# A change to a kernel

A Trainium2 kernel in raw Bass. Each change is traced through the code before it is run; then its result is given, and at the end why.

## The inputs

From the reference program:

~~~python
D_MODEL = 2048
BATCH = 1
SEQ = 512
DEPTH = 2
CHUNK = 64
Q_BLOCK = 2 * CHUNK
N_A = (DEPTH + 1) // 2
N_B = DEPTH - N_A
D_RNN = 5 * D_MODEL // 4
LRU_BLOCKS = 10
LRU_BW = D_RNN // LRU_BLOCKS
CONV_W = 4
LRU_C = 8.0
N_HEADS = 16
HEAD_DIM = 128
D_ATTN = N_HEADS * HEAD_DIM
EPS = 1e-6
kernel_name = "hawk_stickbreak_yoco_trunk"
_drawn_inputs = setup_inputs
def setup_inputs(seed: int = 0) -> dict:
    key = jax.random.key(seed)
    ks = jax.random.split(key, 20)
    def nrm(k, shape, scale):
        return jax.random.normal(k, shape, jnp.float32) * scale
    x = nrm(ks[0], (BATCH, SEQ, D_MODEL), 1.0)
    a_norm = 1.0 + nrm(ks[1], (N_A, D_MODEL), 0.01)
    a_w_in = nrm(ks[2], (N_A, D_MODEL, 2 * D_RNN), D_MODEL ** -0.5)
    a_conv_w = nrm(ks[3], (N_A, CONV_W, D_RNN), CONV_W ** -0.5)
    a_conv_b = nrm(ks[4], (N_A, D_RNN), 0.01)
    a_w_r = nrm(ks[5], (N_A, LRU_BLOCKS, LRU_BW, LRU_BW), LRU_BW ** -0.5)
    a_b_r = nrm(ks[6], (N_A, D_RNN), 0.01)
    a_w_i = nrm(ks[7], (N_A, LRU_BLOCKS, LRU_BW, LRU_BW), LRU_BW ** -0.5)
    a_b_i = nrm(ks[8], (N_A, D_RNN), 0.01)
    u = jax.random.uniform(ks[9], (N_A, D_RNN), jnp.float32, minval=0.9, maxval=0.999)
    a_root = u ** (1.0 / LRU_C)
    a_lambda = jnp.log(a_root) - jnp.log1p(-a_root)
    a_w_out = nrm(ks[10], (N_A, D_RNN, D_MODEL), D_RNN ** -0.5)
    kv_norm = 1.0 + nrm(ks[11], (D_MODEL,), 0.01)
    w_kv = nrm(ks[12], (D_MODEL, 2 * D_ATTN), D_MODEL ** -0.5)
    b_norm = 1.0 + nrm(ks[13], (N_B, D_MODEL), 0.01)
    b_w_in = nrm(ks[14], (N_B, D_MODEL, 2 * D_ATTN), D_MODEL ** -0.5)
    b_w_out = nrm(ks[15], (N_B, D_ATTN, D_MODEL), D_ATTN ** -0.5)
    final_norm = 1.0 + nrm(ks[16], (D_MODEL,), 0.01)
    return {
        "x": x, "a_norm": a_norm, "a_w_in": a_w_in, "a_conv_w": a_conv_w,
        "a_conv_b": a_conv_b, "a_w_r": a_w_r, "a_b_r": a_b_r, "a_w_i": a_w_i,
        "a_b_i": a_b_i, "a_lambda": a_lambda, "a_w_out": a_w_out,
        "kv_norm": kv_norm, "w_kv": w_kv, "b_norm": b_norm, "b_w_in": b_w_in,
        "b_w_out": b_w_out, "final_norm": final_norm,
    }
def setup_inputs(seed=0):
    import zlib
    import numpy as np
    out = dict(_drawn_inputs(seed))
    spreads = {}
    factors = {'a_norm': 8.0,
     'a_b_r': 8.0,
     'a_b_i': 8.0,
     'kv_norm': 8.0,
     'b_norm': 8.0,
     'final_norm': 5.808}
    for name, (base, spread) in spreads.items():
        noise = np.random.default_rng([zlib.crc32(name.encode()), seed]).standard_normal(out[name].shape)
        drawn = base * np.exp(spread * noise) if base else spread * noise
        out[name] = __import__('jax').numpy.asarray(drawn.astype(out[name].dtype))
    for name, factor in factors.items():
        out[name] = (out[name] * factor).astype(out[name].dtype)
    return out
~~~

## The kernel

This version passes the check below. Parts that the changes do not touch are left out, as marked.

~~~python
from contextlib import ExitStack
from itertools import count
import concourse.bass as bass
from concourse import mybir
F32 = mybir.dt.float32
F32R = mybir.dt.float32r
ACT = mybir.ActivationFunctionType
ALU = mybir.AluOpType
AX = mybir.AxisListType
P = 128
S = 512
D = 2048
# ... lines 13 to 15 left out
TT = S // P
HEADS = 16
PAIRS = HEADS // 2
# ... lines 19 to 26 left out
N1, N2, N3 = 36, 20, 16
# ... lines 28 to 31 left out
U4 = U3 + N3 * PAIRS
# ... lines 33 to 47 left out
VG, VP = 4, KD // 2
V_GROUPS = 2
OG = 2
NO = 7 * VP
VOPS = VG * NO
OOPS = OG * NO
# ... lines 54 to 101 left out
def out_operand(q):
    g, o = divmod(q, NO)
    late = 2 * VP - 1
    if q in (1, 2):
        return operand(3 - q)
    if late <= o < late + OUT_LAST:
        return operand(q + 1)
    if o == late + OUT_LAST:
        return operand(g * NO + late)
    if g == OG - 1 and o >= 4 * VP:
        return g, (o - 4 * VP) % VP, ("p2", "p4", "p3")[(o - 4 * VP) // VP]
    return operand(q)
OUT_OPERAND = {out_operand(q): q for q in range(OOPS)}
OUT_RING = OOPS - VP
OB_IN = {12: 0, 13: 1, 14: 2, 15: 3, 17: 4, 19: 5, 21: 6}
OY_IN = {23: 0, 25: 1, 30: 2, 33: 3, 36: 4, 39: 5, 42: 6}
X1T_IN = {27: (2, 1), 29: (3, 1), 37: (2, 0), 38: (3, 0), 40: (0, 1), 41: (1, 1), 50: (0, 0), 52: (1, 0),
          58: (2, 3), 60: (3, 3), 62: (2, 2), 64: (3, 2), 66: (0, 3), 68: (1, 3), 70: (0, 2), 72: (1, 2)}
X1T_GROUP = {27: 0, 29: 0, 37: 1, 38: 1, 40: 1, 41: 1, 50: 2, 52: 2}
U_AT = 2 * VP + AHEAD_V + 3
U_ADD = {31: 0, 32: 1, 41: 2, 42: 3, 45: 4, 47: 5}
GAIN_IN = {76: 0, 80: 1}
LOG1P_TERMS = (1 / 17, 1 / 15, 1 / 13, 1 / 11, 1 / 9, 1 / 7, 1 / 5, 1 / 3)
def build(nc, x, a_norm, a_w_in, a_conv_w, a_conv_b, a_w_r, a_b_r, a_w_i, a_b_i, a_lambda, a_w_out,
          kv_norm, w_kv, b_norm, b_w_in, b_w_out, final_norm, out):
    with ExitStack() as ctx:
        def sb(name, shape, dt=F32, scope=ctx):
            return scope.enter_context(nc.sbuf_tensor(name, shape, dt))
        def gap(name, size, scope=ctx):
# ... lines 131 to 139 left out
        ss = sb("ss", [P, TT])
# ... lines 141 to 143 left out
        ss5 = sb("ss5", [P, TT, 5])
# ... lines 145 to 152 left out
        with ExitStack() as memo:
            or_lo = sb("or_lo", [P, PAIRS, 5, 256], F32R, memo)
            or_hi03 = sb("or_hi03", [P, 4, 5, 256], F32R, memo)
        with ExitStack() as memo:
            or_raw = sb("or_raw", [P, PAIRS, 5, 256], F32, memo)
# ... lines 158 to 200 left out
        with ExitStack() as mem34:
# ... lines 202 to 231 left out
            with ExitStack() as mem4:
                x2 = sb("x2", [P, TT, D], F32, mem4)
# ... lines 234 to 236 left out
        junk = rb
        ib = xbp[:, :, 3:3 + S]
        ps = [ctx.enter_context(nc.psum_tensor(f"ps{b}", [P, S], F32)) for b in range(8)]
# ... lines 240 to 246 left out
        w_used = sem("w_used")
# ... lines 248 to 342 left out
        o_out = sem("o_out")
        ob_in = [sem(f"ob_in{n}") for n in range(2)]
# ... lines 345 to 354 left out
        u_added = sem("u_added")
# ... lines 356 to 359 left out
        c12o_ready = sem("c12o_ready")
        last_done = sem("last_done")
        gained = sem("gained")
        x2_sq = sem("x2_sq")
# ... lines 364 to 399 left out
        def rb_of(half):
            one = rb[:, 256 * half:256 * half + 256].rearrange("p (s n) -> p s n", s=1)
# ... lines 402 to 412 left out
        def out_weights(q):
            if q >= OUT_RING:
                which, a = divmod(2 * (q - OUT_RING), PAIRS)
                return tuple(m[:, which, a:a + 2, :].rearrange("p a c -> p (a c)") for m in (oa_hi, oa_lo))
            slot = q % VRING
            return ((w_hi[:, slot, :], w_lo[:, slot, :]) if slot < RING else
                    (pw_hi[:, slot - RING, :], pw_lo[:, slot - RING, :]))
        def out_raw(i):
            return or_raw[:, i, :, :] if i < PAIRS - 1 else ost[:, 1, 0:5, :]
        def or_hi(i):
            return or_hi03[:, i, :, :] if i < 4 else or_hi47[:, i - 4, :, :]
        x1t_scratch = nc.dram_tensor("x1t_scratch", (S, D), F32).ap()
        o_scratch = nc.dram_tensor("o_scratch", (PAIRS, P, 5 * 256), F32).ap()
        wt_scratch = nc.dram_tensor("wt_scratch", (4, OG, VP * P, 512), F32).ap()
        t_scratch = nc.dram_tensor("t_scratch", (4, VG, VP * P, 512), F32).ap()
        k_scratch = nc.dram_tensor("k_scratch", (D, S), F32).ap()
# ... lines 429 to 431 left out
        def _(sp):
            def load(src, j, first, u):
# ... lines 434 to 436 left out
                if src.shape[0] == 2 * P:
                    dst = dst.rearrange("p (k c) -> p k c", k=2)
                    src = src.rearrange("(k p) c -> p k c", p=P)
# ... lines 440 to 472 left out
            def blocks_in(it, c):
# ... lines 474 to 476 left out
                for n, (odd, half) in enumerate(((0, 0), (0, 1), (1, 1), (1, 0))):
                    row, col = P * (2 * (c // 2) + odd), D + 1024 * (c % 2) + 512 * half
                    src = rows[at(it, 1), row:row + P, col:col + 512].rearrange("n r c -> (n r) c")
# ... lines 480 to 529 left out
            for it in range(B2):
                for j in range(N2):
# ... lines 532 to 534 left out
                    step = N2 * it + j
# ... lines 536 to 544 left out
            def block_store(g, n):
# ... lines 546 to 552 left out
                src = v_f[:, t, 512 * h:512 * h + 512]
# ... lines 554 to 560 left out
            def operand_load(q):
# ... lines 562 to 572 left out
                if name in ("p1", "p2", "p3"):
                    odd, half = {"p1": (0, 0), "p2": (1, 0), "p3": (1, 1)}[name]
                    row, col = P * (2 * i + odd), (D + 1024 * g if g < V_GROUPS else 1024 * (g - V_GROUPS)) + 512 * half
                    src = w_kv[row:row + P, col:col + 512]
                else:
                    if g == VG - 1:
                        sp.wait_ge(t_out[K_SET[VP + i]], 64 * VP + 64 * (K_NTH[VP + i] + 1))
                    src = t_scratch[{"p5": T1, "p6": T2, "p7": T3, "p4": T4}[name]][g][P * i:P * i + P, :]
# ... lines 581 to 594 left out
            def wb_load(p, g):
# ... lines 596 to 598 left out
                for n, (odd, half) in enumerate(((0, 0), (0, 1), (1, 1), (1, 0))):
                    src = rows[at(p, 1), P * odd:P * odd + P, 1024 * g + 512 * half:1024 * g + 512 * half + 512]
# ... lines 601 to 611 left out
            def k_load(p):
                if not isinstance(p, int) or p:
                    sp.wait_ge(z_ready, p * 6)
                src = k_scratch.rearrange("(n m p) c -> n p m c", m=2, p=P)[at(p, 1), :, :, :]
# ... lines 616 to 656 left out
            def out_load(q):
# ... lines 658 to 663 left out
                if name in ("p1", "p2", "p3"):
                    odd, half = {"p1": (0, 0), "p2": (1, 0), "p3": (1, 1)}[name]
                    row, col = P * (2 * i + odd), 1024 * g + 512 * half
                    src = b_w_out[0, row:row + P, col:col + 512]
                else:
# ... lines 669 to 672 left out
                    src = wt_scratch[{"p5": T1, "p6": T2, "p7": T3, "p4": T4}[name]][g][P * i:P * i + P, :]
# ... lines 674 to 694 left out
        def _(pe):
            def product(dst, a_hi, a_lo, b_hi, b_lo, start, stop, check=True):
                for n, (a, b) in enumerate(((a_hi, b_hi), (a_hi, b_lo), (a_lo, b_hi))):
                    mm = pe.matmul(dst, a, b, start=start and n == 0, stop=stop and n == 2,
                                   skip_group_check=not check)
                return mm
            def unit_t(j, u, bank, m_hi, m_lo, k0, k_end, part=(0, 1)):
                pe.wait_ge(lo_ready, u + 1)
                s = j % RING
                for kk in part:
                    for m in range(2):
                        c = 256 * kk + P * m
                        mm = product(ps[bank + m][:, :], w_hi[:, s, c:c + P], w_lo[:, s, c:c + P],
# ... lines 708 to 714 left out
            def turn_x(k0):
                if k0 in X_CHUNKS:
                    pe.wait_ge(x_in[X_CHUNKS.index(k0)], 16)
                for k in (k0, k0 + 1):
                    if k >= 4:
                        pe.wait_ge(x_lo_ready, k - 3)
                    for t in range(TT):
                        mm = pe.transpose(ps[4 + k % 4][:, P * t:P * t + P], xraw[:, t, P * k:P * k + P],
# ... lines 723 to 771 left out
            def turn_x1(it, b, wait=None):
                for m in range(2):
# ... lines 774 to 776 left out
                    for t in range(TT):
                        mm = pe.transpose(ps[2 + 4 * b + m][:, P * t:P * t + P], x1[:, m, P * t:P * t + P], ident[:, :])
# ... lines 779 to 799 left out
            def value_product(q):
# ... lines 801 to 826 left out
                hi_w, lo_w = v_weights(q)
                first_i = i == 0 and name in ("p1", "p6", "p7", "p5")
                if g >= V_GROUPS:
# ... lines 830 to 835 left out
                    for t in range(2):
                        for s in range(2):
                            c = 256 * t + P * s
                            mm = product(ps[banks[t]][:, 256 * s:256 * s + 256], hi_w[:, c:c + P], lo_w[:, c:c + P],
# ... lines 840 to 842 left out
                for t in range(2):
# ... lines 844 to 850 left out
                    mm = product(ps[banks[t]][:, :], left[0], left[1], hi_w, lo_w,
                                 first_i, i == VP - 1, check=False)
                mm.then_inc(op_used, 1)
            def token_sums():
                pe.wait_ge(acc_step, 2 + KD)
                pe.wait_ge(p6_taken, 2)
                for t in range(TT):
                    mm = pe.matmul(ps[0][:, t:t + 1], acc[:, P * t:P * t + P], ones[:, 0:1],
# ... lines 859 to 871 left out
            def scores(it, half, h):
# ... lines 873 to 876 left out
                for i in I_ORDER:
                    bank, c = Z_AT[i]
                    n = P * (i + 1)
                    mm = product(ps[bank][:, c:c + n], q_hi[:, h, P * i:P * i + P], q_lo[:, h, P * i:P * i + P],
# ... lines 881 to 883 left out
            def turn_weights(it, half, h):
                pe.wait_ge(wgt_ready, it * 16 + (8 * half + 4 * h + 4))
                for k in (0, 1, 3, 2):
                    bank, c = WT_AT[k]
                    for i in range(k, TT):
                        mm = pe.transpose(ps[bank][:, c + P * (i - k):c + P * (i - k) + P],
# ... lines 890 to 892 left out
            def values(it, half, h):
# ... lines 894 to 897 left out
                for k in range(TT):
                    a, n = WT_OFF[k], S - P * k
                    mm = product(ps[7][:, P * k:S], v_hi[:, k, P * h:P * h + P], v_lo[:, k, P * h:P * h + P],
# ... lines 901 to 926 left out
            O_PART = {"p7": 0, "p5": 1, "p2": 2, "p4": 3, "p3": 4}
            O_BANK = {"p1": (0, 1), "p2": (0, 1), "p6": (2, 3), "p7": (4, 5), "p4": (4, 5), "p5": (6, 7), "p3": (6, 7)}
            def out_product(q):
# ... lines 930 to 944 left out
                if i == 0:
# ... lines 946 to 949 left out
                    if name == "p5":
                        pe.wait_ge(o_f, 2 * PAIRS)
                        if g:
                            pe.wait_ge(c12o_ready, 2 * g)
# ... lines 954 to 960 left out
                hi_w, lo_w = out_weights(q)
                for t in range(2):
# ... lines 963 to 965 left out
                    else:
                        part = O_PART[name]
                        left = or_hi(i)[:, part, P * t:P * t + P], or_lo[:, i, part, P * t:P * t + P]
                    mm = product(ps[O_BANK[name][t]][:, :], left[0], left[1], hi_w, lo_w,
                                 i == 0 and name in ("p1", "p6", "p7", "p5"), i == VP - 1, check=False)
                mm.then_inc(po_used, 1)
            def last_products(t):
                for q in range(OUT_RING, OOPS):
                    g, i, name = out_operand(q)
                    if t == 0:
                        if i == 0:
                            pe.wait_ge(c22o_ready, 2 * g + 2)
                        pe.wait_ge(po_lo, q + 1)
                    hi_w, lo_w = out_weights(q)
                    part = O_PART[name]
                    mm = product(ps[O_BANK[name][t]][:, :], or_hi(i)[:, part, P * t:P * t + P],
                                 or_lo[:, i, part, P * t:P * t + P], hi_w, lo_w, False, i == VP - 1, check=False)
                mm.then_inc(last_done, 1)
            def two_products(k):
                out_product(2 * k)
                out_product(2 * k + 1)
            pair_rest(B3 - 1, 0, lambda j: proj3(B3 - 1, 1, j))
            pair_rest(B3 - 1, 1, two_products)
            for q in range(2 * TURN, OUT_RING):
                out_product(q)
            for t in range(2):
                last_products(t)
        @block.scalar
        def _(act):
            def split_hi(phase, j, slot):
                col = gain_column(phase, j)
                if col is None:
                    nc.scalar.activation(w_hi[:, slot, :], stage[:, slot, :], ACT.Copy).then_inc(hi_ready, 1)
                    return
                nc.scalar.activation(w_hi[:, slot, 0:256], stage[:, slot, 0:256], ACT.Identity,
# ... lines 1001 to 1003 left out
            def hi(phase, j, u):
                act.wait_ge(stage_full[u % RING], 16 * (u // RING + 1))
                if u >= RING:
                    act.wait_ge(w_used, u - RING + 1)
                split_hi(phase, j, u % RING)
            def hi_at(phase, n, base, it, last, q):
# ... lines 1010 to 1013 left out
                act.wait_ge(w_used, it * n + (base + off - RING + 1))
# ... lines 1015 to 1023 left out
            for j in range(8):
# ... lines 1025 to 1032 left out
                if j >= 1:
                    c = (j - 1) // 2
                    for t in (0, 1) if j % 2 else (2, 3):
                        xs = xraw[:, t, 512 * c:512 * c + 512]
                        nc.scalar.activation(xs, xs, ACT.Square, accum_out=ss5[:, t, c:c + 1]).then_inc(ss_ready, 1)
# ... lines 1038 to 1041 left out
            def work1(it, pos):
# ... lines 1043 to 1052 left out
                if pos in range(18, 26) or pos in range(36, 44):
# ... lines 1054 to 1056 left out
                    if rel == 0:
                        act.wait_ge(w_used, it * N1 + (U1 + 18 * b + 18))
# ... lines 1059 to 1140 left out
            def scale(t, h):
                one = v_f[:, t, 512 * h:512 * h + 512]
# ... lines 1143 to 1232 left out
            def out_hi(it, half, h):
# ... lines 1234 to 1237 left out
                else:
                    act.wait_ge(o_out, it * 32 + (16 * half + 16))
# ... lines 1240 to 1264 left out
            def out_step(q):
                act.wait_ge(op_full[q % VRING], 16 * (len(V_USES[q % VRING]) + q // VRING + 1))
                if q < RING:
                    act.wait_ge(w_used, U4 - RING + q + 1)
                elif q >= OUT_RING:
                    act.wait_ge(po_used, max(OUT_OPERAND[OG - 1, VP - 1, n] for n in ("p1", "p6")) + 1)
                elif q >= VRING:
                    act.wait_ge(po_used, q - VRING + 1)
                nc.scalar.activation(out_weights(q)[0], out_staged(q), ACT.Copy).then_inc(po_hi, 1)
                for at, parts, ready in ((OB_AT, slice(0, 2), ob_hi), (OY_AT, slice(2, 5), oy_hi)):
                    if q in at:
# ... lines 1276 to 1278 left out
                        elif at is OB_AT:
                            act.wait_ge(ob_in[i // 3 if i < 6 else 1], (48, 64)[i // 3 if i < 6 else 1])
# ... lines 1281 to 1284 left out
                        nc.scalar.copy(or_hi(i)[:, parts, :], out_raw(i)[:, parts, :]).then_inc(ready, 1)
                g, o = divmod(q, NO)
                if o == U_AT - 1:
# ... lines 1288 to 1290 left out
                    else:
                        act.wait_ge(u_added, 6 * g)
                        act.wait_ge(c12o_ready, 2 * g)
# ... lines 1294 to 1298 left out
                if g and o == AHEAD_V + 2:
                    squares(c11o_ready, g - 1, 0, 2 * (g - 1))
                    squares(c21o_ready, g - 1, 2, 2 * (g - 1))
                if g and o == AHEAD_V + 5:
                    squares(c12o_ready, g - 1, 0, 2 * (g - 1) + 1)
                if q == OUT_RING - 1:
                    squares(c11o_ready, g, 0, 2 * g)
                bulk_load(q)
            def bulk_load(q):
                if q + VRING == min(OB_IN):
                    act.wait_ge(w_used, U4)
                    act.wait_ge(o_out, 32 + 16 * (PAIRS - 1))
                for place, parts, landed in ((OB_IN, slice(0, 2), lambda p: ob_in[p // 3 if p < 6 else 1]),
                                             (OY_IN, slice(2, 5), lambda p: oy_in[p // 2 if p < 6 else 2])):
                    if q + VRING in place:
                        p = place[q + VRING]
                        src = o_scratch[p].rearrange("p (a c) -> p a c", c=256)
                        act.dma_start(or_raw[:, p, parts, :], src[:, parts, :]).then_inc(landed(p), 16)
                if q + VRING == min(X1T_IN):
                    act.wait_ge(s2o_lo, PAIRS)
                if q + VRING in X1T_IN:
                    t, c = X1T_IN[q + VRING]
                    act.dma_start(x2[:, t, 512 * c:512 * c + 512],
                                 x1t_scratch[P * t:P * t + P, 512 * c:512 * c + 512]
                                 ).then_inc(x1t_in[X1T_GROUP.get(q + VRING, 3)], 16)
# ... lines 1324 to 1329 left out
            squared = count()
            def square(ready, g, t, first, c):
                act.wait_ge(ready, 2 * g + t - first + 1)
                n = next(squared)
                if n:
                    act.wait_ge(x2_sq, n)
                nc.scalar.activation(junk[:, :], x2[:, t, 512 * c:512 * c + 512], ACT.Square,
                                     accum_out=ss5[:, t, c:c + 1]).then_inc(x2_sq, 1)
            def squares(ready, g, first, c):
                for t in (first, first + 1):
                    square(ready, g, t, first, c)
            def body3(it, last):
                for half in range(2):
                    end = last and half == 1
                    for q in range(N3):
                        if q == N3 - 1 and not end:
                            query_hi(it * 2 + (half + 1))
                        if not end or q + AHEAD < N3:
                            hi_at(3, 2 * N3, U3, it, last, N3 * half + q)
                        elif q == N3 - 1:
                            sum_out_hi(it, half)
                            for n in out_steps(q):
                                out_step(n)
                        else:
                            for n in out_steps(q):
                                out_step(n)
                        if q == N3 - 3 and not end:
                            key_hi(it * 2 + (half + 1))
                        if not (end and q == N3 - 1):
                            work3(it, half, q + LOOK)
            with act.Fori(0, B3 - 1) as it:
                body3(it, False)
            body3(B3 - 1, True)
            for q in range(out_steps(N3 - 1)[-1] + 1, OOPS):
                out_step(q)
            g = OG - 1
            squares(c21o_ready, g, 2, 2 * g)
            def root_of(nth, one):
                act.wait_ge(sqrt_in, nth)
                nc.scalar.activation(small[:, 1, one], small[:, 1, one], ACT.Sqrt).then_inc(sqrt_out, 1)
            def scale(nth, t):
                act.wait_ge(rs_ready, nth)
                act.wait_ge(gained, 4)
                nc.scalar.activation(x2[:, t, 0:D // 2], x2[:, t, 0:D // 2], ACT.Identity,
                                     scale=rs_tok[:, t:t + 1]).then_inc(scaled_a, 1)
            root_of(3, slice(2, 4))
            scale(3, 2)
            scale(3, 3)
            square(c12o_ready, g, 0, 0, 2 * g + 1)
            root_of(4, slice(0, 1))
            scale(4, 0)
            square(c12o_ready, g, 1, 0, 2 * g + 1)
            root_of(5, slice(1, 2))
            scale(5, 1)
        @block.vector
        def _(dve):
            own = [0]
            def link(ins):
                own[0] += 1
                ins.then_inc(dve_small, 1)
                dve.wait_ge(dve_small, own[0])
            def lo(phase, j, slot, u):
                dve.wait_ge(hi_ready, u + 1)
                col = gain_column(phase, j)
                if col is None:
                    nc.vector.tensor_tensor(w_lo[:, slot, :], stage[:, slot, :], f(w_hi[:, slot, :]),
                                            ALU.subtract).then_inc(lo_ready, 1)
                    return
                nc.vector.scalar_tensor_tensor(w_lo[:, slot, 0:256], stage[:, slot, 0:256], cT[:, col:col + 1],
                                               f(w_hi[:, slot, 0:256]), ALU.mult, ALU.subtract)
                nc.vector.scalar_tensor_tensor(w_lo[:, slot, 256:512], stage[:, slot, 256:512],
                                               cT[:, col + 1:col + 2], f(w_hi[:, slot, 256:512]),
                                               ALU.mult, ALU.subtract).then_inc(lo_ready, 1)
# ... lines 1403 to 1405 left out
            def rsqrt(total, mean, root, tmp, dst, nth, meanwhile=None):
                link(nc.vector.tensor_scalar(mean, total, 1.0 / D, EPS, ALU.mult, ALU.add))
# ... lines 1408 to 1410 left out
                dve.wait_ge(sqrt_out, nth)
                link(nc.vector.tensor_tensor(tmp, root, root, ALU.mult))
                link(nc.vector.tensor_tensor(tmp, tmp, mean, ALU.mult))
                link(nc.vector.tensor_scalar(tmp, tmp, -0.5, 1.5, ALU.mult, ALU.add))
                nc.vector.tensor_tensor(dst, root, tmp, ALU.mult).then_inc(rs_ready, 1)
                dve.wait_ge(rs_ready, nth)
# ... lines 1417 to 1420 left out
            def take_rb(nth, bank):
                dve.wait_ge(rs_spread, nth)
                nc.vector.tensor_copy(rb[:, :], bank[:, :]).then_inc(rb_ready, 1)
                dve.wait_ge(rb_ready, nth)
            def x_parts(a, b):
                for k in range(a, b):
                    dve.wait_ge(x_hi_ready, k + 1)
                    nc.vector.tensor_tensor(x_lo[:, k, :], ps[4 + k % 4][:, :], f(x_hi[:, k, :]),
                                            ALU.subtract).then_inc(x_lo_ready, 1)
            def table(piece, nth):
                c, n = piece
                dve.wait_ge(rows_turned, nth)
# ... lines 1433 to 1437 left out
            for j in range(8):
# ... lines 1439 to 1441 left out
                if j == 3:
# ... lines 1443 to 1446 left out
                    nc.vector.scalar_tensor_tensor(absl, mx, 2.0, lm, ALU.mult, ALU.add).then_inc(lam_exp, 1)
# ... lines 1448 to 1470 left out
            def work1(it, pos):
                for b in range(2):
# ... lines 1473 to 1479 left out
                    if rel in (9, 10):
                        for tap in (0, 1) if rel == 9 else (2, 3):
                            for m in range(2):
                                wc = cT[:, bass.ds(t0 + (C_CONV + KR * tap + m), 1)]
                                src = xbp[:, m, tap:tap + S]
# ... lines 1485 to 1489 left out
                                else:
                                    dve.wait_ge(conv_step, it * 16 + (8 * b + 2 * tap - 1 + m))
                                    ins = nc.vector.scalar_tensor_tensor(xc[:, m, :], src, wc, xc[:, m, :],
# ... lines 1493 to 1528 left out
            def block_sum(it, c, n):
# ... lines 1530 to 1532 left out
                if n == 0:
                    dve.wait_ge(b_in[c % 2], it * 128 + (64 * (c // 2) + 64))
                    ins = nc.vector.tensor_tensor(b12, b11, b12, ALU.subtract)
                elif n == 1:
                    ins = nc.vector.tensor_scalar(b22, b22, odd, None, ALU.mult)
                else:
# ... lines 1539 to 1541 left out
                    ins = nc.vector.scalar_tensor_tensor(out, left, gain, right, ALU.mult, op)
# ... lines 1543 to 1555 left out
            def work2(it, pos):
                for b in range(2):
                    if pos == 10 * b + 10:
                        dve.wait_ge(w_used, it * N2 + (U2 + 10 * b + 10) + (1 if it == 0 and b == 0 else 0))
                        dve.wait_ge(acc_step, it * 4 + (2 * b + 2))
                        for part in range(2):
                            for m in range(2):
                                tile = bass.ds(it * 4 + (2 * b + m), 1)
                                if part == 0:
                                    sums = ps[4 * b + m][:, :].rearrange("p (a n) -> p a n", a=1)
                                    ins = nc.vector.tensor_tensor(x1[:, m:m + 1, :], sums,
                                                                  f(x_hi[:, tile, :]), ALU.add)
                                else:
                                    dve.wait_ge(res_step, it * 8 + (4 * b + m + 1))
                                    ins = nc.vector.tensor_tensor(x1[:, m:m + 1, :], x1[:, m:m + 1, :],
# ... lines 1571 to 1578 left out
            def operand_lo(q):
                g, i, name = operand(q)
                hi_w, lo_w = v_weights(q)
                dve.wait_ge(op_hi, q + 1)
                if name in ("p1", "p2", "p3", "p5"):
                    odd = name in ("p2", "p3")
                    ins = nc.vector.scalar_tensor_tensor(lo_w, v_staged(q), kv_gain(2 * i + odd), f(hi_w),
                                                         ALU.mult, ALU.subtract)
                else:
                    ins = nc.vector.tensor_tensor(lo_w, v_staged(q), f(hi_w), ALU.subtract)
# ... lines 1589 to 1617 left out
            def make_c12(g):
                dve.wait_ge(op_used, OPERAND[g, VP - 1, "p3"] + 1)
                for t in range(2):
                    nc.vector.tensor_tensor(v_f[:, t, 512:1024], u2[:, t, :], ps[6 + t][:, :],
                                            ALU.subtract).then_inc(c12_ready, 1)
# ... lines 1623 to 1650 left out
            def key_sum(m, n):
                even, odd = kv_gain(2 * (m % VP)), kv_gain(2 * (m % VP) + 1)
                b11, b12, b22, b21 = (key_block(m, e) for e in range(4))
                if n == 0:
                    dve.wait_ge(b_in[K_SET[m]], 64 * VP + 64 * (K_NTH[m] + 1))
                    ins = nc.vector.tensor_tensor(b12, b11, b12, ALU.subtract)
                elif n == 1:
                    ins = nc.vector.tensor_scalar(b22, b22, odd, None, ALU.mult)
                else:
# ... lines 1660 to 1662 left out
                    ins = nc.vector.scalar_tensor_tensor(out, left, gain, right, ALU.mult, op)
# ... lines 1664 to 1726 left out
            def turned_lo(it, half, h):
                for n, (bank, a, w) in enumerate(BANK_COLS):
                    dve.wait_ge(wt_hi_ready, it * 12 + (6 * half + 3 * h + n + 1))
                    nc.vector.tensor_tensor(wt_lo[:, a:a + w], ps[bank][:, 0:w], f(wt_hi[:, a:a + w]),
                                            ALU.subtract).then_inc(wt_lo_ready, 1)
# ... lines 1732 to 1735 left out
            def out_sums(it, half, pos):
                p = it * 2 + half
                one = bass.ds(p, 1)
                a11, a21, a12, a22 = (kf[:, h:h + 1, c:c + 256] for h in range(2) for c in (0, 256))
                s3_o, s1_o, s4_o, s2_o = (ost[:, half, n:n + 1, :] for n in (0, 1, 4, 5))
                if pos == 20:
                    dve.wait_ge(o_hi_ready, p + 1)
                    nc.vector.tensor_tensor(oa_lo[:, 1, one, :], a11, f(oa_hi[:, 1, one, :]),
                                            ALU.subtract).then_inc(o_lo_ready, 1)
                if pos == 22:
                    dve.wait_ge(o_f, p * 2 + 2)
                    dve.wait_ge(o_out, p * 16 + 16)
                    nc.vector.tensor_tensor(s1_o, a21, a22, ALU.add).then_inc(so_step, 1)
                    dve.wait_ge(so_step, p * 2 + 1)
                    nc.vector.tensor_tensor(s2_o, s1_o, a11, ALU.subtract).then_inc(s2o_raw, 1)
                    nc.vector.tensor_tensor(s3_o, a21, a11, ALU.subtract).then_inc(so_step, 1)
                if pos == 23:
# ... lines 1753 to 1755 left out
                    nc.vector.tensor_tensor(s4_o, s2_o, a12, ALU.subtract).then_inc(o_lo_ready, 1)
                    dve.wait_ge(s2o_hi, p + 1)
                    nc.vector.tensor_tensor(oa_lo[:, 0, one, :], s2_o, f(oa_hi[:, 0, one, :]),
                                            ALU.subtract).then_inc(s2o_lo, 1)
            def take_gate(it, half):
                dve.wait_ge(w_used, it * (2 * N3) + (U3 + N3 * half + 16))
# ... lines 1762 to 1764 left out
            def work3(it, half, pos):
                if pos == 12:
                    dve.wait_ge(v_hi_ready, it * 2 + (half + 1))
                    nc.vector.tensor_tensor(v_lo[:, :, :], f(v_lo[:, :, :]), f(v_hi[:, :, :]),
                                            ALU.subtract).then_inc(v_lo_ready, 1)
# ... lines 1770 to 1784 left out
            def weight_sum(it, half, n):
# ... lines 1786 to 1788 left out
                out, left, right, op = ((b12, b11, b12, ALU.subtract), (b22, b22, b12, ALU.add),
                                        (b11, b11, b22, ALU.subtract), (b21, b21, b22, ALU.subtract))[n]
# ... lines 1791 to 1795 left out
            def out_step(q):
                hi_w, lo_w = out_weights(q)
                dve.wait_ge(po_hi, q + 1)
                nc.vector.tensor_tensor(lo_w, out_staged(q), f(hi_w), ALU.subtract).then_inc(po_lo, 1)
                for at, parts, high, ready in ((OB_AT, slice(0, 2), ob_hi, ob_lo), (OY_AT, slice(2, 5), oy_hi, oy_lo)):
                    if q in at:
                        i = at[q]
                        dve.wait_ge(high, i + 1)
                        nc.vector.tensor_tensor(or_lo[:, i, parts, :], out_raw(i)[:, parts, :],
                                                f(or_hi(i)[:, parts, :]), ALU.subtract).then_inc(ready, 1)
                g, o = divmod(q, NO)
                if o == U_AT:
                    for t in range(2):
                        dve.wait_ge(p6o_taken, 2 * g + t + 1)
                        nc.vector.tensor_tensor(uo[:, t, :], uo[:, t, :], ps[t][:, :], ALU.add).then_inc(uo_ready, 1)
                for e, (t, h) in enumerate(((2, 1), (3, 1), (2, 0), (3, 0), (0, 1), (1, 1))):
                    if U_ADD.get(o) == e:
                        if g:
                            dve.wait_ge(x1t_in[3], 16 * 8)
                        else:
                            dve.wait_ge(x1t_in[0 if e < 2 else 1], 32 if e < 2 else 64)
                        dve.wait_ge(uo_ready, 2 * g + t % 2 + 1)
                        piece(lambda x: nc.vector.tensor_tensor(x, x, uo[:, t % 2, :], ALU.add), g, t, h, u_added)
                if o == 4 * VP + AHEAD_V - 1:
                    dve.wait_ge(po_used, OUT_OPERAND[g, VP - 1, "p7"] + 1)
                    for t in (2, 3):
                        dve.wait_ge(u_added, 6 * g + t - 1)
                        piece(lambda x: nc.vector.tensor_tensor(x, x, ps[2 + t][:, :], ALU.add), g, t, 1, p7o_added)
                if o == 4 * VP + AHEAD_V:
                    dve.wait_ge(po_used, OUT_OPERAND[g, VP - 1, "p5"] + 1)
                    for t in (2, 3):
                        dve.wait_ge(p7o_added, 2 * g + t - 1)
                        piece(lambda x: nc.vector.tensor_tensor(x, x, ps[4 + t][:, :], ALU.subtract), g, t, 1,
# ... lines 1829 to 1834 left out
                if g and o == AHEAD_V:
                    make_c12(g - 1, 0)
                    make_c12(g - 1, 1)
                if g and o in GAIN_AT:
                    t, c = GAIN_AT[o]
                    if o == min(GAIN_AT):
                        dve.wait_ge(g_fin_in, 32)
                        dve.wait_ge(x2_sq, 8)
                    x = x2[:, t, 512 * c:512 * c + 512]
                    nc.vector.tensor_tensor(x, x, g_fin[:, 512 * c:512 * c + 512], ALU.mult)
                if q == OUT_RING - VP + AHEAD_V:
                    make_c11(g)
                for e, (t, c) in enumerate(((2, 3), (3, 3), (0, 2), (1, 2))):
                    if q == OOPS - 4 + e:
                        dve.wait_ge(x2_sq, 10 if c == 3 else 12)
                        x = x2[:, t, 512 * c:512 * c + 512]
                        nc.vector.tensor_tensor(x, x, g_fin[:, 512 * c:512 * c + 512], ALU.mult).then_inc(gained, 1)
            GAIN_AT = {2 * VP + 12 + 2 * n: (n % 4, n // 4) for n in range(8)}
            def piece(op, g, t, h, ready):
                c = 1024 * g + 512 * h
                op(x2[:, t, c:c + 512]).then_inc(ready, 1)
            def make_c11(g):
                dve.wait_ge(po_used, OUT_OPERAND[g, VP - 1, "p2"] + 1)
                for t in range(2):
                    piece(lambda x: nc.vector.tensor_tensor(x, x, ps[t][:, :], ALU.add), g, t, 0, c11o_ready)
            def make_c21(g):
                dve.wait_ge(po_used, OUT_OPERAND[g, VP - 1, "p4"] + 1)
                for t in (2, 3):
                    dve.wait_ge(u_added, 6 * g + t + 1)
                    piece(lambda x: nc.vector.tensor_tensor(x, x, ps[2 + t][:, :], ALU.add), g, t, 0, c21o_ready)
            def make_c12(g, t):
                if g < OG - 1:
                    dve.wait_ge(po_used, OUT_OPERAND[g, VP - 1, "p3"] + 1)
                else:
                    dve.wait_ge(last_done, t + 1)
                dve.wait_ge(u_added, 6 * g + t + 5)
                piece(lambda x: nc.vector.tensor_tensor(x, x, ps[6 + t][:, :], ALU.subtract), g, t, 1, c12o_ready)
            def body3(it, last):
                for half in range(2):
                    end = last and half == 1
                    for q in range(N3):
                        if q == N3 - 1 and not end:
# ... lines 1877 to 1879 left out
                        if not end or q + AHEAD < N3:
                            lo_at(3, 2 * N3, U3, it, last, N3 * half + q)
                        elif q == N3 - 1:
# ... lines 1883 to 1888 left out
                        for n in W_SUM.get(q, ()):
                            weight_sum(it, half, n)
                        if not (end and q == N3 - 1):
                            work3(it, half, q + LOOK)
            with dve.Fori(0, B3 - 1) as it:
                body3(it, False)
            body3(B3 - 1, True)
            for q in range(out_steps(N3 - 1)[-1] + 1, OOPS):
                out_step(q)
            g = OG - 1
            make_c21(g)
            def root_of(nth, one, squared):
                dve.wait_ge(x2_sq, squared)
                link(nc.vector.tensor_reduce(ss[:, one], ss5[:, one, 0:4], AX.X, ALU.add))
                rsqrt(ss[:, one], small[:, 0, one], small[:, 1, one], small[:, 2, one], rs_tok[:, one], nth)
            def scale(t):
                done, last = ((3, 2), (2, 3))[t < 2]
                nc.vector.tensor_scalar(x2[:, t, 512 * done:512 * done + 512], x2[:, t, 512 * done:512 * done + 512],
                                        rs_tok[:, t:t + 1], None, ALU.mult)
                nc.vector.scalar_tensor_tensor(x2[:, t, 512 * last:512 * last + 512],
                                               x2[:, t, 512 * last:512 * last + 512], rs_tok[:, t:t + 1],
                                               g_fin[:, 512 * last:512 * last + 512], ALU.mult,
                                               ALU.mult).then_inc(scaled_b, 1)
            root_of(3, slice(2, 4), 14)
            dve.wait_ge(gained, 4)
            scale(2)
            make_c12(g, 0)
            scale(3)
            root_of(4, slice(0, 1), 15)
            scale(0)
            make_c12(g, 1)
            root_of(5, slice(1, 2), 16)
            scale(1)
        @block.gpsimd
        def _(pool):
            nc.gpsimd.memset(ident[:, :], 0.0).then_inc(id_made, 1)
            nc.gpsimd.memset(ones[:, :], 1.0).then_inc(id_made, 1)
            pool.wait_ge(id_made, 2)
            nc.gpsimd.affine_select(out=ident[:, :], in_=ident[:, :], compare_op=ALU.not_equal, fill=1.0, base=0,
                                    pattern=[[-1, P]], channel_multiplier=1).then_inc(id_made, 1)
# ... lines 1929 to 1931 left out
            with pool.Fori(0, BLOCKS) as n:
                for m in range(2):
                    pool.wait_ge(xc_hi_ready, n * 2 + (m + 1))
                    nc.gpsimd.tensor_tensor(xc_lo[:, m, :], xc[:, m, :], f(xc_hi[:, m, :]),
                                            ALU.subtract).then_inc(xc_lo_ready, 1)
# ... lines 1937 to 1939 left out
                for m in range(2):
                    pool.wait_ge(y_hi_ready, n * 2 + (m + 1))
                    nc.gpsimd.tensor_tensor(y_lo[:, bass.ds(n * 2 + m, 1), :], gate[:, m:m + 1, :],
                                            f(y_hi[:, bass.ds(n * 2 + m, 1), :]),
                                            ALU.subtract).then_inc(y_lo_ready, 1)
            for half in range(2):
                nc.gpsimd.memset(acc[:, 256 * half:256 * half + 256], 0.0).then_inc(acc_step, 1)
            def token_sums(n):
                one = n if isinstance(n, int) else bass.ds(n, 1)
# ... lines 1949 to 1953 left out
                one_sum = lambda which: s_raw[:, which, one, :]
                for nth, (which, lhs, rhs, op) in enumerate(((S1, half(x_even, 1), half(x_odd, 1), ALU.add),
                                                             (S3, half(x_even, 1), half(x_even, 0), ALU.subtract),
# ... lines 1957 to 1960 left out
                    if which in (S2, S4):
                        pool.wait_ge(s_step, n * 4 + nth)
                    nc.gpsimd.tensor_tensor(one_sum(which), lhs, rhs, op).then_inc(s_step, 1)
            def squares(n):
                for m in range(2):
# ... lines 1966 to 1968 left out
                    nc.gpsimd.tensor_tensor(acc[:, :], acc[:, :], sq[:, m, :], ALU.add).then_inc(acc_step, 1)
# ... lines 1970 to 1985 left out
            for g in range(V_GROUPS, VG):
                for ready, rows, h in ((c22_ready, (2, 3), 1), (c21_ready, (2, 3), 0), (c12_ready, (0, 1), 1)):
                    for n, t in enumerate(rows):
                        pool.wait_ge(ready, 2 * g + n + 1)
                        one = by_half(v_f[:, t, 512 * h:512 * h + 512])
                        nc.gpsimd.tensor_tensor(one, one, rb_of(t // 2), ALU.mult).then_inc(k_scaled, 1)
# ... lines 1992 to 1996 left out
            nc.gpsimd.memset(ost[:, 0, 5, :], 0.0).then_inc(o_out, 32)
# ... lines 1998 to 2040 left out
~~~

## The check

Each version is built for the chip and then run in the instruction-level simulator with its race detector on. The run must end, and the outputs must be finite and agree with the reference within bounds. A version can fail by a data race, a semaphore race, a deadlock, NaN or inf, wrong values, a read of memory that it has not written, or a refusal by the build. The simulator fills memory that was never written with NaN and refuses most reads of bytes that still belong to an earlier tile.

## Change 1, to the kernel above

~~~diff
--- before.py
+++ after.py
@@ -981,6 +981,14 @@
                     mm = product(ps[O_BANK[name][t]][:, :], or_hi(i)[:, part, P * t:P * t + P],
                                  or_lo[:, i, part, P * t:P * t + P], hi_w, lo_w, False, i == VP - 1, check=False)
                 mm.then_inc(last_done, 1)
+            def last_half(part):
+                c = 256 * part
+                for q in range(OUT_RING, OOPS):
+                    i = out_operand(q)[1]
+                    hi_w, lo_w = out_weights(q)
+                    mm = product(ps[7][:, c:c + 256], or_hi(i)[:, 4, P:2 * P], or_lo[:, i, 4, P:2 * P],
+                                 hi_w[:, c:c + 256], lo_w[:, c:c + 256], False, i == VP - 1, check=False)
+                mm.then_inc(last_done, 1)
             def two_products(k):
                 out_product(2 * k)
                 out_product(2 * k + 1)
@@ -988,8 +996,9 @@
             pair_rest(B3 - 1, 1, two_products)
             for q in range(2 * TURN, OUT_RING):
                 out_product(q)
-            for t in range(2):
-                last_products(t)
+            last_products(0)
+            for part in range(2):
+                last_half(part)
         @block.scalar
         def _(act):
             def split_hi(phase, j, slot):
@@ -1378,7 +1387,12 @@
             square(c12o_ready, g, 0, 0, 2 * g + 1)
             root_of(4, slice(0, 1))
             scale(4, 0)
-            square(c12o_ready, g, 1, 0, 2 * g + 1)
+            for part in range(2):
+                act.wait_ge(c12o_ready, 2 * g + 2 + part)
+                act.wait_ge(x2_sq, next(squared))
+                c = D - 512 + 256 * part
+                nc.scalar.activation(junk[:, 0:256], x2[:, 1, c:c + 256], ACT.Square,
+                                     accum_out=ss5[:, 1, 3 + part:4 + part]).then_inc(x2_sq, 1)
             root_of(5, slice(1, 2))
             scale(5, 1)
         @block.vector
@@ -1862,6 +1876,14 @@
                 for t in (2, 3):
                     dve.wait_ge(u_added, 6 * g + t + 1)
                     piece(lambda x: nc.vector.tensor_tensor(x, x, ps[2 + t][:, :], ALU.add), g, t, 0, c21o_ready)
+            def last_c12_halves():
+                dve.wait_ge(u_added, 6 * (OG - 1) + 6)
+                for part in range(2):
+                    dve.wait_ge(last_done, 2 + part)
+                    c = D - 512 + 256 * part
+                    x = x2[:, 1, c:c + 256]
+                    nc.vector.tensor_tensor(x, x, ps[7][:, 256 * part:256 * part + 256],
+                                            ALU.subtract).then_inc(c12o_ready, 1)
             def make_c12(g, t):
                 if g < OG - 1:
                     dve.wait_ge(po_used, OUT_OPERAND[g, VP - 1, "p3"] + 1)
@@ -1897,9 +1919,9 @@
                 out_step(q)
             g = OG - 1
             make_c21(g)
-            def root_of(nth, one, squared):
+            def root_of(nth, one, squared, parts=4):
                 dve.wait_ge(x2_sq, squared)
-                link(nc.vector.tensor_reduce(ss[:, one], ss5[:, one, 0:4], AX.X, ALU.add))
+                link(nc.vector.tensor_reduce(ss[:, one], ss5[:, one, 0:parts], AX.X, ALU.add))
                 rsqrt(ss[:, one], small[:, 0, one], small[:, 1, one], small[:, 2, one], rs_tok[:, one], nth)
             def scale(t):
                 done, last = ((3, 2), (2, 3))[t < 2]
@@ -1916,8 +1938,8 @@
             scale(3)
             root_of(4, slice(0, 1), 15)
             scale(0)
-            make_c12(g, 1)
-            root_of(5, slice(1, 2), 16)
+            last_c12_halves()
+            root_of(5, slice(1, 2), 17, 5)
             scale(1)
         @block.gpsimd
         def _(pool):
~~~

### Trace

1. The hunks, in the diff's order.
 - PE: new `last_half(part)` writes `ps[7][:, c:c + 256]` and increments `last_done`.
 - PE: `last_products(0)` stays; `last_products(1)` becomes `last_half(0)` and `last_half(1)`.
 - ACT: the last `square` becomes two 256-column squares of `x2[:, 1]`, writing `junk[:, 0:256]` and `ss5[:, 1, 3]`, `ss5[:, 1, 4]`, with waits on `c12o_ready` and `x2_sq`.
 - DVE: new `last_c12_halves` waits on `u_added` and `last_done`, reads halves of `ps[7]` and updates `x2`.
 - DVE: `root_of` takes `parts`.
 - DVE: the last calls use the new helper, threshold 17 and 5 parts.

2. Are the operands the ones that `last_products(1)` used? `VP` = 8 is taken from KD = 16, NO = 56, OOPS = 112, OUT_RING = 104. For q = 104, g = 1 and o = 48, so `(48-32)//8` = 2 gives "p3" with i = 0. At q = 108, i = 4; at q = 111, i = 7. `O_PART["p3"]` is 4 and `O_BANK["p3"][1]` is 7, which match the literal 4, `P:2 * P` and `ps[7]`. The weight slices 0:256 and 256:512 cover the 512 columns once. The operands agree.

3. Does accumulation survive the split? Every new product passes start False, so no `first_mm` clears the bank. The earlier p5 products, started at i = 0, set the bits over all 512 columns. Each half adds 8 × 3 matmuls onto its own columns, and stop falls only at i = 7. The Trainium skill says a matmul without `first_mm` adds where the bit is set, so the sums keep their values.

4. Are the weights and the bank ready? `last_products(0)` waits `po_lo` up to 112 and `c22o_ready` up to 4 before its matmuls. Both halves are issued later on the same queue, and the skill states that matmuls start and complete in program order. The removed t = 1 call carried no wait of its own, since both waits stood under `if t == 0`. Nothing is lost.

5. Semaphore counts of `last_done`. `last_products(0)` makes 1, `last_half(0)` makes 2, `last_half(1)` makes 3. `make_c12(1, 0)` waits 1; the new loop waits 2 and 3. All come from PE in order, so no other increment can meet a threshold.

6. Counts of `c12o_ready`. Group 0 gives 2 and `make_c12(1, 0)` gives 3. The halves give 4 and 5. ACT waits `2 * g + 2 + part` = 4 and 5 with g = 1. The `u_added` wait is 6 + 6 = 12, equal to the old `6 * 1 + 1 + 5`.

7. Counts of `x2_sq`. The old code had 16 squares, the final one waiting for 15. The two replacements take `next(squared)` = 15 and 16 and raise the count to 16 and 17. `root_of(5, ..., 17, 5)` waits 17. `junk` is reused only after the previous square is complete. No cycle appears: ACT needs DVE's subtractions, which wait for PE and the already made `u_added` and stand behind `root_of(4)`, whose square and root ACT issues before these waits.

8. Is `ss5[:, 1, 4]` fresh? `ss5` is `[P, TT, 5]`, so index 4 is in range. Part 1 writes column 4 and part 0 writes column 3; the reduce of 0:5 follows 17. The other rows still sum 0:4, so any old column 4 there stays out. The five parts are columns 0, 1, 2 and two halves of the fourth block: the right total.

9. Are the `x2` columns right? c = 1536 and 1792, and `1024 * 1 + 512` = 1536. The halves cover 1536:2048. ACT reads a half after its own increment while DVE may write the other half; those bytes are disjoint, and SBUF has no bank rule like PSUM's. `scale(1)` comes after `root_of(5)`, which waits for both squares. That closes.

10. Who touches `ps[7]` while DVE reads its first half? PE issues `last_half(0)`, increments `last_done` to 2, and goes straight into `last_half(1)`. Its code has no wait: the loop is `for q in range(OUT_RING, OOPS)`, then `product(ps[7][:, c:c + 256]`, with c = 256. It writes all 128 partitions of bank 7 in 24 matmuls.

11. DVE, with part = 0, executes `dve.wait_ge(last_done, 2)` and then reads `ps[7][:, 0:256]`. The bytes 0 to 1023 of the bank differ from PE's 1024 to 2047. A `[P, S]` float32 tensor is 2048 bytes per partition, so both halves lie in one bank, and in the same four quadrants. The Trainium skill's PSUM page states that a TensorE write and a VectorE read in one bank and quadrant collide even at disjoint columns, and that software must guard by bank.

12. Can anything else keep them apart? Only `last_done` at 3 would put the read behind PE, and it is asked for part 1 alone. DVE has `scale(3)`, `root_of(4)` and `scale(0)` before the helper, which may delay the read. That delay is a matter of timing: no semaphore from DVE reaches PE before `last_half(1)`, and no PE increment later than 2 is awaited. PE's first matmul of part 1 can start while DVE reads, so the pair is unordered.

13. How does the version before avoid this? `last_products(1)` writes bank 7 while `make_c12(g, 0)` reads `ps[6 + 0]`, bank 6. `make_c12(g, 1)` waits for 2, after PE's last matmul. Before the change each bank passed whole from PE to DVE; the split takes this away for bank 7.

14. The part = 1 read waits 3, after all PE work, and has no such partner. ACT touches no PSUM in this tail; its squares read `x2`.

15. Weighing: counts, addresses, sums and accumulation bits hold, and no hang is seen. The one fault is the unordered DVE read of bank 7 beside PE's writes of its other half. The bytes do not overlap, so a detector that compares bytes only, or a schedule in which DVE arrives late, would let it through. The forecast is a PSUM bank conflict.

Verdict before the run: it fails with a data race (chance of passing: 30 in 100).

### Result

The version failed with a data race.

~~~text
PsumBankConflict: PSUM bank conflict (core 0): DVE READ(ps7) and the earlier PE WRITE(ps7) both use PSUM bank 7, partitions 0-31, and nothing orders them: the earlier instruction is PE instruction #8061 and engine DVE is only synchronized with PE instructions through #8037.
Prior Instruction I-8811 :  PE Matmult out=[dt.float32@ps7_set+256:[[512, 128], [1, 256]]] in=[dt.float32r@oa_hi_set+3840:[[4096, 128], [1, 256]], dt.float32r@or_lo_set+10112:[[10240, 128], [1, 128]]] start_tensor_calc=False stop_tensor_calc=True tile_size=(128, 128) tile_position=(0, 0)  update:S[last_done]++1
Current Instruction I-14856 : DVE TensorTensor wait:S[last_done]>=2 out=[dt.float32@x2_set+3584:[[8192, 128], [1, 256]]] in=[dt.float32@x2_set+3584:[[8192, 128], [1, 256]], dt.float32@ps7_set:[[512, 128], [1, 256]]] op=AluOpType.subtract  update:S[c12o_ready]++1
~~~

## Trying a fix

Step 11 found it: PE #8061, the stopping matmul of `last_half(1)`, writes `ps7_set+256`, while DVE's read of `ps7_set` waits `last_done>=2`, hence PE only through #8037: 24 matmuls unordered. The later half needs another bank; `ps[1]` is free after `make_c11`.

~~~diff
--- before.py
+++ after.py
@@ -984,9 +984,12 @@
             def last_half(part):
                 c = 256 * part
+                if part:
+                    pe.wait_ge(c11o_ready, 2 * OG)
                 for q in range(OUT_RING, OOPS):
                     i = out_operand(q)[1]
                     hi_w, lo_w = out_weights(q)
-                    mm = product(ps[7][:, c:c + 256], or_hi(i)[:, 4, P:2 * P], or_lo[:, i, 4, P:2 * P],
-                                 hi_w[:, c:c + 256], lo_w[:, c:c + 256], False, i == VP - 1, check=False)
+                    mm = product(ps[7 - 6 * part][:, c:c + 256], or_hi(i)[:, 4, P:2 * P], or_lo[:, i, 4, P:2 * P],
+                                 hi_w[:, c:c + 256], lo_w[:, c:c + 256], part == 1 and i == 0, i == VP - 1,
+                                 check=False)
                 mm.then_inc(last_done, 1)
             def two_products(k):
@@ -1880,8 +1883,10 @@
                 dve.wait_ge(u_added, 6 * (OG - 1) + 6)
                 for part in range(2):
-                    dve.wait_ge(last_done, 2 + part)
                     c = D - 512 + 256 * part
                     x = x2[:, 1, c:c + 256]
-                    nc.vector.tensor_tensor(x, x, ps[7][:, 256 * part:256 * part + 256],
+                    if part:
+                        link(nc.vector.tensor_tensor(x, x, ps[7][:, 256:512], ALU.subtract))
+                    dve.wait_ge(last_done, 2 + part)
+                    nc.vector.tensor_tensor(x, x, ps[7 - 6 * part][:, 256 * part:256 * part + 256],
                                             ALU.subtract).then_inc(c12o_ready, 1)
             def make_c12(g, t):
~~~

PE leaves bank 7 at `last_done` 2. The second half starts afresh in bank 1 once `c11o_ready` is 4; DVE subtracts p5's upper half from bank 7 and, at 3, p3's from bank 1. `link` orders the two in-place subtractions. No published count changes. The remaining risk is an unseen late use of bank 1 or a slightly different rounding; both look small, so a pass is likely. Chance of passing: 88 in 100.

The patched version passed the check.

The run confirms that the patched program passes the check; it was not run on a chip. The fault is cured, and both halves stay. The cost is bank 1 and one more DVE subtraction. The `c11o_ready` wait was not tested alone and repeats an order already held: ACT's `squares(c11o_ready, g, 0, 2 * g)` precedes the last `po_hi`. `link` adds one increment of `dve_small`, which DVE itself awaits.

## Why change 1 failed

The deciding rule is in the message and in step 11: two engines must be kept apart per bank and quadrant, and disjoint columns do not help.

A chip would be harmed whenever the read and the writes overlap in time: it raises `PSUM_COLLISION`, and the colliding read mostly gets wrong data. Whether they overlap in this kernel's timing was not tried on a chip.

The trace in hindsight. The forecast was right, and steps 10 to 12 decided it. Step 12 is false as worded where it says that "no semaphore from DVE reaches PE before `last_half(1)`": `last_products(0)` waits for `po_lo`, which DVE raises. DVE makes those increments before the read of bank 7, so they do not order it against `last_half(1)`.

Step 15 is false where it says that "a schedule in which DVE arrives late, would let it through". The message calls the PE write the earlier instruction and still refuses the read, because the check goes by semaphore order and not by arrival.

The result also settles that the checker judges these two engines' PSUM accesses by bank, not by bytes. Step 2 took `VP` = 8 from a `KD` that is left out; the 24 matmuls agree with it. The patched version shows that the split itself was sound once the second half had a bank of its own.

To carry over. Wherever two engines access one PSUM bank in the same quadrant, two reads included, check that semaphores order the two accesses. Disjoint columns do not make the overlap legal, so a tile that is split by columns for an early read needs this check for each part.
